# A change to a kernel

A Trainium2 kernel in raw Bass. Each change is traced through the code before it is run; then its result is given, and at the end why.

## The inputs

From the reference program:

~~~python
D_MODEL = 1024
BATCH = 1
SEQ = 512
DEPTH = 2
N_MIX_HEADS = 16
HEAD_DIM = D_MODEL // N_MIX_HEADS
N_HEADS_DIL = 6
DILATED_PAIRS = ((128, 1), (512, 4), (2048, 16))
N_HEADS_DIFF = 4
DIFF_QK_DIM = HEAD_DIM // 2
N_HEADS_SB = 6
D_MIX = (N_HEADS_DIL + N_HEADS_DIFF + N_HEADS_SB) * HEAD_DIM
IN_SIZES = (N_HEADS_DIL * HEAD_DIM,) * 3 + (N_HEADS_DIFF * 2 * DIFF_QK_DIM,) * 2 + (N_HEADS_DIFF * HEAD_DIM,) + (N_HEADS_SB * HEAD_DIM,) * 3
D_IN = sum(IN_SIZES)
D_FF = 2816
Q_BLOCK = 128
NORM_EPS = 1e-6
N_NORMS = 6
D_MIX_2 = D_MODEL
HG_WIDTH = D_MIX_2 // 2
HG_HEAD_DIM = 128
HG_HEADS = HG_WIDTH // HG_HEAD_DIM
HG_CHUNK = 64
NSA_WIDTH = D_MIX_2 - HG_WIDTH
NSA_HEAD_DIM = 64
NSA_HEADS = NSA_WIDTH // NSA_HEAD_DIM
NSA_KV_GROUPS = 2
NSA_HPG = NSA_HEADS // NSA_KV_GROUPS
CMP_BLOCK = 32
CMP_STRIDE = 16
CMP_HIDDEN = 128
SLC_BLOCK = 64
SLC_TOPK = 16
SLC_LOCAL = 2
WINDOW = 512
Q_BLOCK_2 = 64
N_BUCKETS = 32
MAX_DISTANCE = 128
ALPHA = (2.0 * DEPTH) ** 0.25
def setup_inputs(seed=0):
    out = dict(first_inputs(seed))
    for name, value in second_inputs(seed + 1).items():
        if name != "x":
            out[name + "_2"] = value
    return out
def setup_inputs(seed=0):
    import zlib
    import numpy as np
    out = dict(_drawn_inputs(seed))
    spreads = {}
    factors = {'diff_subln_gain': 3.321,
     'hg_lb_param_2': 4.544,
     'hg_norm_w_2': 8.0,
     'cmp_pos_k_2': 64.0,
     'cmp_pos_v_2': 47.011,
     'rel_bias_2': 8.0}
    for name, (base, spread) in spreads.items():
        noise = np.random.default_rng([zlib.crc32(name.encode()), seed]).standard_normal(out[name].shape)
        drawn = base * np.exp(spread * noise) if base else spread * noise
        out[name] = __import__('jax').numpy.asarray(drawn.astype(out[name].dtype))
    for name, factor in factors.items():
        out[name] = (out[name] * factor).astype(out[name].dtype)
    return out
~~~

## The kernel

This version passes the check below. Parts that the changes do not touch are left out, as marked.

~~~python
from contextlib import ExitStack
import math
import numpy as np
import concourse.bass as bass
from concourse import mybir
F32 = mybir.dt.float32
F32R = mybir.dt.float32r
BF16 = mybir.dt.bfloat16
ALU = mybir.AluOpType
ACT = mybir.ActivationFunctionType
AX_X = mybir.AxisListType.X
P = 128
S = 512
NT = S // P
# ... lines 15 to 29 left out
DH = 64
# ... lines 31 to 33 left out
HG = 4
NSA = 8
LEVELS = 7
# ... lines 37 to 40 left out
class Layout:
    def __init__(self, tensor, width):
        self.tensor, self.width, self.at = tensor, width, 0
    def take(self, n):
        a = self.at
        self.at += n
        assert self.at <= self.width, (self.at, self.width)
        return self.tensor[:, a:self.at]
def triangle(a):
    return [0, 512, 896, 1152][a]
def build(nc, t):
    ctx = ExitStack()
    with ctx:
        bank = [ctx.enter_context(nc.psum_tensor(f"bank{i}", [P, 512], F32)) for i in range(8)]
        base = -(-nc.sbuf_base // 64) * 64
        def at(name, floats, shape, dt=F32):
            n = int(np.prod(shape[1:])) * (2 if dt == BF16 else 4)
            assert base + 4 * floats + n <= nc.sbuf_usable_end, name
            return nc.alloc_sbuf_tensor_at(name, shape, dt, offset=base + 4 * floats)
        xT = at("xT", 0, [P, KD, S])
        yT = at("yT", 4096, [P, KD, S])
        hH = at("hH", 8192, [P, KD, S], F32R)
        hL = at("hL", 12288, [P, KD, S], F32R)
        ring = at("ring", 16384, [P, NSLOT, WIDE])
        wH = at("wH", 18432, [P, NSLOT, WIDE], F32R)
        wL = at("wL", 20480, [P, NSLOT, WIDE], F32R)
        work = at("work", 22528, [P, 3072])
        small = at("small", 25600, [P, 512])
        mats = at("mats", 26112, [P, 7, P])
        matsb = at("matsb", 27008, [P, 2, P], BF16)
        M = 27136
        guH = at("guH", M, [P, KF, S], F32R)
        guL = at("guL", M + KF * S, [P, KF, S], F32R)
        early = at("early", 8192, [P, KD, S])
        spareH = at("spareH", M + (2 * KF - 4) * S, [P, WIDE], F32R)
        spareL = at("spareL", M + (2 * KF - 2) * S, [P, WIDE], F32R)
        gfull = at("gfull", M + 2 * KF * S, [P, 2, S])
        MW = ((nc.sbuf_usable_end - base) // 4 - M - S) // 16 * 16
        spH = at("spH", M + 16 * S, [P, 2, 1280], F32R)
        spL = at("spL", M + 16 * S + 2560, [P, 2, 1280], F32R)
        negR = at("negR", M + MW - 2 * P, [P, 2, P], F32R)
        acc = at("acc", M + MW, [P, S])[:, :]
        mix = at("mix", M, [P, MW])
        projT = mix[:, 0:16 * S].rearrange("p (c s) -> p c s", c=16)
        nsem = {}
        def sem(name):
            nsem[name] = ctx.enter_context(nc.semaphore(name))
            return nsem[name]
# ... lines 89 to 129 left out
        o_taken = sem("o_taken")
        z_ready = sem("z_ready")
        z_abs = sem("z_abs")
        z_exp = sem("z_exp")
        z_ln = sem("z_ln")
        z_sp = sem("z_sp")
        z_cum = sem("z_cum")
        z_parts = sem("z_parts")
        z_w = sem("z_w")
        z_pv = sem("z_pv")
        d_sq = sem("d_sq")
        d_sum = sem("d_sum")
        d_rs = sem("d_rs")
        d_out = sem("d_out")
        y_done = sem("y_done")
        tile_done = sem("tile_done")
        early_out = sem("early_out")
        c_ready = sem("c_ready")
        w_in1 = sem("w_in1")
        win = sem("win")
        c_hid = sem("c_hid")
        c_act = sem("c_act")
        c_out = sem("c_out")
        c_done = sem("c_done")
        c_norm = sem("c_norm")
        c_zero = sem("c_zero")
        c_half = sem("c_half")
        c_turn = sem("c_turn")
        c_back = sem("c_back")
        f_act = sem("f_act")
        f_dve = sem("f_dve")
        k_turn = sem("k_turn")
        k_back = sem("k_back")
        suf_ready = sem("suf_ready")
        suf_exp = sem("suf_exp")
        kd_ready = sem("kd_ready")
        dec_ready = sem("dec_ready")
        dec_exp = sem("dec_exp")
        q_dec = sem("q_dec")
# ... lines 169 to 175 stand in the diff
        hsq = sem("hsq")
        hsum = sem("hsum")
        hrs = sem("hrs")
        hout = sem("hout")
        hmix = sem("hmix")
        silu_g = sem("silu_g")
        gate_ready = sem("gate_ready")
        sc = Layout(work, 3072)
        sq = sc.take(2 * S).rearrange("p (b s) -> p b s", b=2)
        lnv = sc.take(S)
        rs = sc.take(S)
        tmp = sc.take(2 * S).rearrange("p (b s) -> p b s", b=2)
        gnext = small[:, 344:352]
        rlog = small[:, 340:344]
        rcol = small[:, 336:340]
        NEG1, MEAN, HEAD_MEAN, NEG_FROM, IDENT, AFTER, MASK = range(7)
        onesD, blk64, negL, ident, negones = (mats[:, i, :] for i in (MEAN, HEAD_MEAN, NEG_FROM, IDENT, NEG1))
        def slot_sem(eng, n, i=0, per=0):
            eng.wait_ge(slot_in[n % NSLOT], i * (16 * per // NSLOT) + 16 * (n // NSLOT + 1))
        def landed(eng, n, i=0, per=0):
            eng.wait_ge(w_lo, i * per + (n + 1))
        spares = set()
        def parts_of(n, per=0):
            if per == 0 and n in spares:
                return spareH[:, :], spareL[:, :]
            return wH[:, n % NSLOT, :], wL[:, n % NSLOT, :]
        def product(eng, out, n, c0, c1, hi, lo, first, last, per=0):
            a, b = (v[:, c0:c1] for v in parts_of(n, per))
            eng.matmul(out, a, hi, start=first, stop=False)
            eng.matmul(out, a, lo, start=False, stop=False)
            return eng.matmul(out, b, hi, start=False, stop=last)
        def load(eng, n, src, width, i=0, per=0):
            if per or n >= NSLOT:
                eng.wait_ge(w_lo, i * per + (n - NSLOT + 1))
            eng.dma_start(ring[:, n % NSLOT, 0:width], src).then_inc(slot_in[n % NSLOT], 16)
        def stream(eng, layer, arr, first, count, n0, width):
            def src(k):
                return arr[bass.ds(layer, 1), bass.ds(k, 1), :, 0:width].rearrange("a b p n -> (a b p) n")
            loops = count // NSLOT
# ... lines 215 to 226 left out
        def hi(eng, n, width=WIDE, i=0, per=0):
# ... lines 228 to 233 left out
        def lo(eng, n, width=WIDE, i=0, per=0):
# ... lines 235 to 247 left out
        def add_squares(eng, r, m, i=0, per=0):
# ... lines 249 to 257 left out
            eng.tensor_tensor(acc, acc, sq[:, m % 2, :], ALU.add).then_inc(sq_used, 1)
        def sum_x_squares(eng, p):
            eng.wait_ge(xsq_ready, 8 * p + 8)
            eng.tensor_reduce(acc, yT[:, :, :].rearrange("p c s -> p s c"), AX_X, ALU.add).then_inc(xsq_summed, 1)
# ... lines 262 to 267 left out
        def pe_stat_in(eng, p, columns=False):
# ... lines 269 to 274 left out
        def act_root(eng, q, eps, on=6):
# ... lines 276 to 294 left out
        def rest(eng, h0, m, gains):
# ... lines 296 to 298 left out
            else:
                eng.scalar_tensor_tensor(hL[:, m, :], xT[:, m, :], gains[:, m:m + 1], hH[:, m, :],
                                         ALU.mult, ALU.subtract).then_inc(h_ready, 1)
        def scaled(eng, n, m, g):
            if n + m >= 2:
                eng.wait_ge(x_ready, n + m - 1)
            eng.scalar_tensor_tensor(tmp[:, m % 2, :], yT[:, m, :], g[:, m:m + 1], rs,
                                     ALU.mult, ALU.mult).then_inc(t_ready, 1)
        def moved(eng, n, m, b):
            eng.wait_ge(t_ready, n + m + 1)
            if b is None:
                eng.tensor_tensor(xT[:, m, :], xT[:, m, :], tmp[:, m % 2, :], ALU.add).then_inc(x_ready, 1)
            else:
                eng.tensor_scalar(xT[:, m, :], tmp[:, m % 2, :], b[:, m:m + 1], None, ALU.add).then_inc(x_ready, 1)
        def dve_post(eng, q, n, g, h0=None, gains=None, b=None):
# ... lines 314 to 322 left out
        def pair_of(eng, n, h0, banks=(0, 2)):
# ... lines 324 to 331 left out
        def pe_ffn(eng, c, n0, h0, free, stat=None):
# ... lines 333 to 381 left out
        def act_y(eng, r, n1, per_tile, m, i=0, per=0):
# ... lines 383 to 385 left out
        def dve_y(eng, r, m, i=0, per=0):
# ... lines 387 to 395 left out
        def act_silu(eng, c, n0, stat=None):
# ... lines 397 to 451 left out
        def dve_ffn(eng, c, n0, scaled):
            steps = 3 if scaled else 2
            with eng.Fori(0, KF // 2) as i:
                for k in range(2):
# ... lines 456 to 458 left out
                    if scaled:
                        eng.wait_ge(slots_done, i * 4 + (n0 + 2 * k + 1))
                        eng.tensor_tensor(tmp[:, k, :], bank[k][:, :], rs, ALU.mult).then_inc(g_scaled, 1)
                    eng.wait_ge(slots_done, i * 4 + (n0 + 2 * k + 2))
                    if scaled:
                        eng.tensor_tensor(full, up, rs, ALU.mult).then_inc(gsteps, 1)
# ... lines 465 to 468 left out
                    eng.tensor_tensor(full, tmp[:, k, :], up, ALU.mult).then_inc(gsteps, 1)
# ... lines 470 to 478 left out
        def pe_proj_T(eng, n0, a, z, banks, h0=None, stat=None):
# ... lines 480 to 498 left out
        def dve_proj_T(eng, j):
            eng.wait_ge(slots_done, (n_in + j if j < T_FIRST else late_slot(j - T_FIRST)) + 1)
            p = T_ORDER[j]
            eng.scalar_tensor_tensor(projT[:, p, :], bank[j % 3 if j < T_FIRST else 6][:, :], T_SCALES[p], rs,
                                     ALU.mult, ALU.mult).then_inc(tp_free, 1)
        def pe_late(eng, half):
            s, part = divmod(half, 2)
# ... lines 506 to 523 left out
        def pe_proj_N(eng, n0, banks, w=512, per=(2, 2, 2, 2), taken=None):
# ... lines 525 to 540 left out
        def dve_proj_N(eng, n0, banks, dst, w=512, slots=4, scale=None):
            eng.wait_ge(slots_done, n0 + slots)
            for b in range(NT):
                if scale is None:
                    eng.tensor_copy(dst[:, b, :], bank[banks[b]][:, 0:w]).then_inc(vp_free, 1)
                else:
                    eng.tensor_scalar(dst[:, b, :], bank[banks[b]][:, 0:w], scale[:, b:b + 1], None,
                                      ALU.mult).then_inc(vp_free, 1)
        V1 = yT[:, :, :].rearrange("p c s -> p (c s)").rearrange("p (b n) -> p b n", b=NT)
        sc = Layout(mix, MW)
# ... lines 551 to 581 left out
        def pe_soft(eng):
# ... lines 583 to 627 left out
            for u in range(len(units) + LAG + 1):
# ... lines 629 to 638 left out
                for half in late_halves(u):
                    pe_late(eng, half)
            mean_square(1)
            z_pair(eng, 0, (1, 3, 2))
        def dve_soft(eng):
            def post(u):
# ... lines 645 to 650 left out
                if n == 4:
                    for g in range(2):
                        second = prob[c + 2 + g][:, 0:w]
                        eng.tensor_scalar(second, second, stat[:, 34 + c + g:35 + c + g], negcol,
                                          ALU.mult, ALU.mult).then_inc(p_second, 1)
                for g in range(2):
                    mine, r = prob[c + g][:, 0:w], stat[:, 32 + c + g:33 + c + g]
                    if n == 4:
                        eng.wait_ge(p_second, 2 * (u - NT * DIL // 2) + g + 1)
                        eng.scalar_tensor_tensor(mine, mine, r, prob[c + 2 + g][:, 0:w],
                                                 ALU.mult, ALU.add).then_inc(p_norm, 1)
                    else:
                        eng.tensor_scalar(mine, mine, r, None, ALU.mult).then_inc(p_norm, 1)
            def take(pair):
                b = bank[HEADS_OUT][:, :]
                if pair < DIL // 2:
                    eng.wait_ge(o_hi, pair + 1)
                    eng.tensor_tensor(OUT_L[pair], b, OUT_H[pair], ALU.subtract).then_inc(o_taken, 1)
                else:
                    n = pair - DIL // 2
                    eng.wait_ge(d_rs, 2 * n + 2)
                    eng.scalar_tensor_tensor(dfull[:, n, :], b, subg, lnv, ALU.mult, ALU.mult).then_inc(o_taken, 1)
            for u in range(len(units) + LAG + 2):
# ... lines 674 to 677 left out
                if u < len(units):
                    pair, i = units[u]
                    w = (i + 1) * P
                    for k in range(first_map[u], len(maps)):
# ... lines 682 to 687 left out
                        eng.tensor_tensor_reduce(prob[k % PR][:, 0:w], bank[k % 4][:, 0:w],
                                                 tab1[:, 2 * pair + g, S - w:S], 1.0, 3.0e38, ALU.add, ALU.min,
# ... lines 690 to 702 left out
            def take(pair):
                eng.wait_ge(o_ready, pair + 1)
                b = bank[HEADS_OUT][:, :]
                if pair < DIL // 2:
                    eng.activation(OUT_H[pair], b, ACT.Copy).then_inc(o_hi, 1)
                else:
                    if pair > DIL // 2:
                        eng.wait_ge(d_sum, pair - DIL // 2)
                    eng.activation(dsq, b, ACT.Square).then_inc(d_sq, 1)
# ... lines 712 to 749 left out
        def z_pair(eng, pair, parts=(0, 1, 3, 2)):
# ... lines 751 to 800 left out
        def dve_stick(eng):
            def take(pair):
                eng.wait_ge(o_hi, DIL // 2 + pair + 1)
                eng.tensor_tensor(OUT_L[5 + pair], bank[7][:, :], OUT_H[5 + pair],
                                  ALU.subtract).then_inc(o_taken, 1)
            def softplus(h, a):
                c0, c1 = zcols(a, a * P, S)
                sp = softp[:, h % 2, triangle(a):triangle(a) + c1 - c0]
                eng.scalar_tensor_tensor(sp, zb(h, a)[:, c0:c1], 0.0, sp, ALU.max, ALU.add).then_inc(z_sp, 1)
# ... lines 810 to 849 left out
            def take(pair):
                eng.wait_ge(z_pv, 2 * pair + 2)
                eng.activation(OUT_H[5 + pair], bank[7][:, :], ACT.Copy).then_inc(o_hi, 1)
# ... lines 853 to 871 left out
        def pe_tile(eng, out, n0, per, m, made, parts_h, parts_l, qs=None):
            for q in range(per) if qs is None else qs:
                slot, pos = divmod(m * per + q, 8)
# ... lines 875 to 887 left out
        def pe_early1(eng, m, qs=None):
# ... lines 889 to 909 left out
        def dve_out1(eng):
            eng.wait_ge(early_out, KD)
            for m in range(KD):
                eng.wait_ge(*tile_end(n_out + A1, B1, m, KD - 1))
                eng.tensor_tensor(yT[:, m, :], bank[4 + m % 2][:, :], early[:, m, :], ALU.add).then_inc(y_done, 1)
# ... lines 915 to 931 left out
        def start_layer(block):
            names = sorted(nsem, key=lambda name: nsem[name].num)
            cuts = [0] + [names.index([n for n in names if n in found][k]) for k in (3, 6, 9)] + [len(names)]
            def clear(eng, quarter):
                mine = names[cuts[quarter]:cuts[quarter + 1]]
                first = 0
                for k in range(1, len(mine) + 1):
                    if k == len(mine) or nsem[mine[k]].num != nsem[mine[k - 1]].num + 1:
                        eng.sem_clear(range(nsem[mine[first]].num, nsem[mine[k - 1]].num + 1))
                        first = k
                for name in mine:
# ... lines 943 to 958 left out
        spares.add(2)
# ... lines 960 to 1030 left out
        with nc.Fori(0, DEPTH) as layer:
            with nc.Block() as block:
# ... lines 1033 to 1085 left out
                def _(dve):
                    sum_x_squares(dve, 0)
                    dve.wait_ge(par_in, 64)
                    dve.tensor_scalar(ghalf, gcol, 0.5, None, ALU.mult).then_inc(seq, 1)
                    dve.tensor_tensor(lamprod, lam_in[:, 0:64].rearrange("p (a n) -> p a n", a=2),
                                      lam_in[:, 64:128].rearrange("p (a n) -> p a n", a=2), ALU.mult).then_inc(seq, 1)
                    dve.wait_ge(seq, 2)
                    dve.tensor_reduce(lamtmp[:, 0:2], lamprod, AX_X, ALU.add).then_inc(seq, 1)
                    dve.tensor_scalar(subg, subg, small[:, 99:100], None, ALU.mult).then_inc(seq, 1)
# ... lines 1095 to 1100 left out
                    sum_x_squares(dve, 1)
                    dve.wait_ge(rs_ready, 3)
                    for j in range(T_FIRST):
                        dve_proj_T(dve, j)
                    dve.wait_ge(r_steps, 2)
                    dve_proj_N(dve, n_in + T_FIRST, V_BANKS[0], V1[:, :, 0:512], scale=rcol)
                    dve_proj_N(dve, n_in + T_FIRST + 4, V_BANKS[1], V1[:, :, 512:1024], scale=rcol)
                    dve.wait_ge(par_ready, 1)
                    dve.tensor_tensor(lamtmp[:, 4:5], lamtmp[:, 3:4], lamtmp[:, 2:3], ALU.subtract).then_inc(seq, 1)
                    dve.wait_ge(seq, 5)
                    dve.tensor_scalar(negcol, lamtmp[:, 4:5], lam_in[:, 128:129], None, ALU.subtract).then_inc(seq, 1)
                    dve.wait_ge(seq, 6)
                    dve.wait_ge(tab_in, 16)
                    dve_soft(dve)
                    dve_stick(dve)
                    dve_out1(dve)
                    dve_post(dve, 3, 8, gcol[:, 24:32], 16, gcol[:, 32:40])
                    sum_x_squares(dve, 2)
                    dve.wait_ge(rs_ready, 5)
                    dve_ffn(dve, 1, n_ffn1, True)
                    dve_ys(dve, 2)
                    dve_post(dve, 5, 16, ghalf[:, 40:48], 24, gnext)
                @block.gpsimd
                def _(pool):
                    pool_ffn(pool, n_ffn0)
                    los(pool, n_in + 2, n_out + 2)
                    pool_diff(pool)
                    los(pool, n_out + 2, n_ffn1 + 2)
                    pool_ffn(pool, n_ffn1)
                    lo(pool, n_next + 2)
            with nc.Block() as block:
                start_layer(block)
        HQ, HGT, NQ, KCM, VCM, KSL, KWI = 0, 4, 8, 12, 13, 14, 15
        yflat = yT[:, :, :].rearrange("p c s -> p (c s)")
        sc = Layout(mix, MW)
        sc.take(16 * S)
        forget_at = sc.at
        LF = sc.take(2048).rearrange("p (b n) -> p b n", b=NT)
        HV = sc.take(2048).rearrange("p (b n) -> p b n", b=NT)
# ... lines 1140 to 1146 stand in the diff
        g1, b1, g2, b2 = (small[:, 8 * n:8 * n + 8] for n in range(4))
        flags = sc.take(4)
        vg = sc.take(NT * VG).rearrange("p (b n) -> p b n", b=NT)
        gate = sc.take(NT * 24).rearrange("p (b n) -> p b n", b=NT)
        chid = sc.take(128).rearrange("p (k n) -> p k n", k=2)
        kcmp = sc.take(32)
        vcmp = sc.take(128)
        valid = sc.take(1)
        both_at = sc.at
        winK = sc.take(32 * NCMP).rearrange("p (i n) -> p i n", i=16)
        winV = sc.take(32 * NCMP).rearrange("p (i n) -> p i n", i=16)
        w1k = yflat[:, 0:2048].rearrange("p (i n) -> p i n", i=16)
        w1v = yflat[:, 2048:4096].rearrange("p (i n) -> p i n", i=16)
        sc.at = both_at
        kN = sc.take(2048).rearrange("p (b n) -> p b n", b=NT)
        kT = sc.take(2048).rearrange("p (h s) -> p h s", h=HG)
# ... lines 1163 to 1169 stand in the diff
        T2 = mix[:, t_at + 2048:t_at + 4096].rearrange("p (b n) -> p b n", b=NT)
        logA, logB = kT[:, 0, :], kT[:, 1, :]
        lbp0, lbp1 = T2[:, 2, :], T2[:, 3, :]
        E = yflat[:, 0:2048].rearrange("p (r n) -> p r n", r=2)
        QI = yflat[:, 3584:4096].rearrange("p (r s) -> p r s", r=4)
        KDE = yflat[:, 2048:3584].rearrange("p (b n) -> p b n", b=3)
        def wide(v):
            return v.unsqueeze(1).broadcast_to([P, NT, 512])
        def step(ins, count):
            ins.then_inc(count, 1)
        def dve_forget(eng):
            eng.wait_ge(slots_done, n_in2 + 3)
            step(eng.tensor_tensor(T1[:, 0, :], lbp1, lbp0, ALU.subtract), f_dve)
            dve_windows(eng, 1)
            eng.wait_ge(f_act, 3)
            step(eng.scalar_tensor_tensor(T1[:, 1, :], T1[:, 0, :], 0.0, T1[:, 1, :], ALU.max, ALU.add), f_dve)
            eng.wait_ge(f_dve, 2)
            step(eng.tensor_scalar(logB, T1[:, 1, :], flags[:, 1:2], None, ALU.mult), f_dve)
            step(eng.tensor_tensor(T1[:, 2, :], T1[:, 0, :], T1[:, 1, :], ALU.subtract), f_dve)
            eng.wait_ge(f_dve, 4)
            step(eng.tensor_scalar(logA, T1[:, 2, :], flags[:, 0:1], flags[:, 2:3], ALU.mult, ALU.add), f_dve)
            eng.wait_ge(f_dve, 5)
        def dve_forget_gates(eng):
            eng.wait_ge(f_act, 6)
            step(eng.scalar_tensor_tensor(T2, LF, 0.0, T1, ALU.min, ALU.subtract), f_dve)
            eng.wait_ge(f_dve, 6)
            step(eng.tensor_tensor(T2, T2, wide(logB), ALU.add), f_dve)
            eng.wait_ge(f_dve, 7)
            eng.wait_ge(c_hid, 1)
            step(eng.tensor_tensor(kN, T2, LF, ALU.subtract), f_dve)
            step(eng.tensor_tensor(T1, wide(logA), T2, ALU.subtract), f_dve)
            eng.wait_ge(f_dve, 9)
            step(eng.tensor_tensor(LF, wide(logA), T2, ALU.max), f_dve)
        def dve_forget_last(eng):
            eng.wait_ge(f_act, 10)
            eng.wait_ge(f_dve, 10)
            step(eng.tensor_tensor(LF, LF, T1, ALU.add), f_dve)
        def act_forget(eng, n):
            if n in (1, 2, 4, 5, 9):
# ... lines 1209 to 1234 left out
        def dve_windows(eng, kind):
            if kind == 0:
                eng.wait_ge(tp_free, 2)
            for dst, j, pos_ in ((winK, KCM, posk), (winV, VCM, posv))[kind:kind + 1]:
                for g in range(2):
                    lo = g * DH
                    src = projT[lo:lo + DH, j, :].rearrange("p (n i) -> p i n", i=16)
                    for odd in range(2):
                        out = dst[odd * DH:(odd + 1) * DH, :, g * NCMP:(g + 1) * NCMP]
                        for half in range(2):
                            at_pos = pos_[lo:lo + DH, 16 * half + odd:16 * half + odd + 15:2]
                            eng.tensor_tensor(out[:, 8 * half:8 * half + 8, :],
                                              src[:, odd:odd + 15:2, half:half + NCMP],
                                              at_pos.unsqueeze(2).broadcast_to([DH, 8, NCMP]),
                                              ALU.add).then_inc(win, 1)
# ... lines 1250 to 1291 left out
        def pe_turn(eng, j, kcs=range(KD)):
# ... lines 1293 to 1306 left out
                    mm = eng.transpose(bank[K_BANKS[h]][:, b * P:(b + 1) * P], kN[:, b, h * P:(h + 1) * P], ident)
                mm.then_inc(k_turn, 1)
        def pe_hgrn_suffix(eng):
            eng.wait_ge(f_dve, 11)
            eng.wait_ge(c_done, 5)
            eng.wait_ge(tp_free, 9)
            eng.wait_ge(span_in, 16)
            for b in range(3):
                eng.matmul(bank[SUF_BANKS[b]][:, :], mats[:, AFTER, :], LF[:, b, :],
                           start=True, stop=True).then_inc(suf_ready, 1)
        def act_hgrn_turn(eng):
            for h in range(HG):
                eng.wait_ge(k_turn, h + 1)
                if h == 0:
                    eng.wait_ge(f_dve, 10)
                eng.activation(kT[:, h, :], bank[K_BANKS[h]][:, :], ACT.Copy).then_inc(k_back, 1)
        def act_hgrn_suffix(eng):
            for b in range(3):
                eng.wait_ge(suf_ready, b + 1)
                eng.activation(KDE[:, b, :], bank[SUF_BANKS[b]][:, :], ACT.Exp).then_inc(suf_exp, 1)
        def dve_hgrn_keys(eng):
            for b in range(3):
                eng.wait_ge(suf_exp, b + 1)
                eng.tensor_tensor(KDE[:, b, :], KDE[:, b, :], kN[:, b, :], ALU.mult).then_inc(kd_ready, 1)
        HU = HG * NT
        def pe_hgrn(eng):
            eng.wait_ge(suf_exp, 3)
            eng.wait_ge(kd_ready, 3)
            eng.wait_ge(vp_free, 8)
            def decays(u):
                h, b = divmod(u, NT)
                if u:
                    eng.wait_ge(dec_exp, 2 * u)
                for half in range(2):
                    mm = eng.matmul(bank[half][:, :], LF[:, b, h * P:(h + 1) * P],
                                    span[:, half * 512:half * 512 + 512], start=True, stop=True)
                mm.then_inc(dec_ready, 1)
            def scores(u):
                h, b = divmod(u, NT)
                eng.wait_ge(q_dec, 2 * u + 2)
                eng.wait_ge(k_dec, u + 1)
                if u:
                    eng.wait_ge(a_mask, 2 * u)
                for l in range(LEVELS):
                    eng.matmul(bank[2 + l // 4][:, (l % 4) * P:(l % 4 + 1) * P], KL[:, u % 2, l, :],
                               QR[:, u % 2, l, :], start=True, stop=True, skip_group_check=True)
                eng.matmul(bank[3][:, 3 * P:4 * P], kT[:, h, b * P:(b + 1) * P],
                           projT[:, HQ + h, b * P:(b + 1) * P], start=True, stop=True,
                           skip_group_check=True).then_inc(a_ready, 1)
            def mean_square(h):
                eng.wait_ge(hsq, h + 1)
                eng.wait_ge(st_ready, min(3 * h + 6, 12))
                if h == HG - 1:
                    eng.wait_ge(hrs, 2 * h - 1)
                eng.matmul(bank[7][:, :], onesD, sq[:, h % 2, :], start=True, stop=True).then_inc(hsum, 1)
            def update(u):
                h, b = divmod(u, NT)
                if b == NT - 1:
                    return
                if b == 0 and h >= 2:
                    eng.wait_ge(hrs, 2 * h - 3)
                n = 3 * h + b
                if n:
                    eng.wait_ge(st_ready, n)
                eng.matmul(bank[7][:, 0:P], KDE[:, b, h * P:(h + 1) * P], HV[:, b, h * P:(h + 1) * P],
# ... lines 1372 to 1378 stand in the diff
                mm = eng.matmul(o, HV[:, b, h * P:(h + 1) * P], scs[:, u % 2, :], start=True,
                                stop=(b == 0), skip_group_check=True)
                if b:
                    n = 3 * h + b - 1
                    eng.wait_ge(st_ready, n + 1)
                    mm = eng.matmul(o, ST[:, n % 4, :], QI[:, u % 4, :], start=False, stop=True,
                                    skip_group_check=True)
                mm.then_inc(ho_ready, 1)
            decays(0)
            for u in range(HU + 2):
                if u < HU:
                    if u + 1 < HU:
                        decays(u + 1)
                    scores(u)
                    if u >= 7 and u % NT == NT - 1:
                        mean_square(u // NT - 1)
                    update(u)
                if 1 <= u <= HU:
                    output(u - 1)
                if u < 2 * LATE2:
                    pe_turn(eng, T2_EARLY + u // 2, range(4 * (u % 2), 4 * (u % 2) + 4))
            mean_square(HG - 1)
        LATE2 = 16 - T2_EARLY
        def late2_done(u):
            return u // 2 - 1 if u % 2 == 0 and 1 <= u // 2 <= LATE2 else None
        def act_hgrn(eng):
            for u in range(HU + 4):
                if u < HU:
                    eng.wait_ge(dec_ready, u + 1)
                    if u >= 2:
                        eng.wait_ge(q_dec, 2 * u - 2)
                        eng.wait_ge(k_dec, u - 1)
                        eng.wait_ge(st_ready, (u - 1) // NT * 3 + min((u - 1) % NT, 3))
                    for half in range(2):
                        eng.activation(E[:, u % 2, half * 512:half * 512 + 512], bank[half][:, :],
                                       ACT.Exp).then_inc(dec_exp, 1)
                if u >= 2 and (u - 2) % NT == NT - 1 and u - 2 < HU:
                    h = (u - 2) // NT
                    eng.wait_ge(ho_ready, 4 * (h + 1))
                    eng.activation(sq[:, h % 2, :], bank[4 + h % 2][:, :], ACT.Square).then_inc(hsq, 1)
                if late2_done(u) is not None:
                    act_turn(eng, T2_EARLY + late2_done(u))
                    n = n_in2 + T2_SLOT[T2_EARLY + late2_done(u)] + 2
                    hi(eng, n, width(n))
                if (u >= 8 and u % NT == 0) or u == HU + NT - 1:
                    h = min(u // NT - 2, HG - 1) if u < HU + NT - 1 else HG - 1
                    eng.wait_ge(hsum, h + 1)
                    eng.activation(lnv, bank[7][:, :], ACT.Ln, bias=EPS_RMS, scale=D / P).then_inc(hrs, 1)
                    eng.wait_ge(hrs, 2 * h + 1)
                    if h:
                        eng.wait_ge(hout, h)
# ... lines 1430 to 1435 stand in the diff
                eng.wait_ge(dec_exp, 2 * u + 2)
                if u >= 2:
                    eng.wait_ge(a_ready, u - 1)
                if u >= 4:
                    eng.wait_ge(ho_ready, u - 3)
# ... lines 1441 to 1453 stand in the diff
                if u < HU:
                    h, b = divmod(u, NT)
# ... lines 1456 to 1466 stand in the diff
                        if n >= 4:
                            eng.wait_ge(ho_ready, (n - 4) // 3 * NT + (n - 4) % 3 + 2)
                        if b == 0:
                            eng.tensor_copy(ST[:, n % 4, :], bank[7][:, 0:P]).then_inc(st_ready, 1)
                        else:
                            eng.wait_ge(st_ready, n)
# ... lines 1473 to 1493 stand in the diff
                    eng.wait_ge(hout, h + 1)
                    eng.wait_ge(silu_g, 4)
                    eng.tensor_tensor(full, tmp[:, h % 2, :], full, ALU.mult).then_inc(hmix, 1)
                elif part == 1:
                    eng.wait_ge(hmix, 3 * h + 1)
                    eng.tensor_copy(guH[:, HQ + h, :], full).then_inc(hmix, 1)
                else:
                    eng.wait_ge(hmix, 3 * h + 2)
# ... lines 1502 to 1508 stand in the diff
                if u >= 9 and (u - 9) % NT < 3:
                    gated((u - 9) // NT, (u - 9) % NT)
            for u in range(HU, HU + 8):
                if (u - 9) % NT < 3:
                    gated((u - 9) // NT, (u - 9) % NT)
        sc.at = both_at
        pslot = [sc.take(4 * S).rearrange("p (w g s) -> p w g s", w=2, g=2) for _ in range(2)]
        pslot.append(mix[:, span_at:span_at + 4 * S].rearrange("p (w g s) -> p w g s", w=2, g=2))
        probS = sc.take(4096)
        probC = projT[:, KCM:KCM + 2, :]
        pslot_c = sc.take(4 * P).rearrange("p (r m n) -> p r m n", r=2, m=2)
        st3 = sc.take(64)
        least, sums, recip = ([st3[:, 6 * (3 * k + r):6 * (3 * k + r) + 6] for r in range(3)] for k in range(3))
        pT = [probS.rearrange("p (w j s) -> p w j s", w=2, j=NT), yflat.rearrange("p (w j s) -> p w j s", w=2, j=NT)]
        NU = 4 * NT
        CMP, SLC, WIN = range(3)
        MADE = ((CMP, 0), (SLC, 1), (CMP, 1), (SLC, 0), (WIN, 1), (WIN, 0))
        READ = ((SLC, 1), (CMP, 0), (CMP, 1), (SLC, 0), (WIN, 1), (WIN, 0))
        WRITTEN = (2, 3, 3, 4, 5, 6)
        FREED = (3, 1, 3, 4, 5, 6)
        def cw(i):
            return 8 * i + 7
        def cmp_slot(u, g):
            hp, i = divmod(u, NT)
            at = 64 * (i % 2) + 32 * g
            return pslot_c[:, hp % 2, i // 2, at:at + cw(i)]
        def score_bank(w, g, m):
            if w == CMP:
                return bank[4][:, 64 * g:64 * g + m]
            return bank[2 * (w - 1) + g][:, 0:m]
        def pe_nsa(eng):
            eng.wait_ge(hout, 4)
            eng.wait_ge(tp_free, 16)
            def scores(u):
                hp, i = divmod(u, NT)
                n = (i + 1) * P
                for o, (w, g) in enumerate(MADE):
                    lo = g * DH
                    keys = (kcmp[lo:lo + DH, 0:cw(i)], projT[lo:lo + DH, KSL, 0:n], projT[lo:lo + DH, KWI, 0:n])[w]
# ... lines 1548 to 1551 left out
                    eng.matmul(score_bank(w, g, cw(i) if w == CMP else n), projT[lo:lo + DH, NQ + hp, i * P:(i + 1) * P],
                               keys, start=True, stop=True).then_inc(s_ready, 1)
# ... lines 1554 to 1573 left out
                o = bank[7]
                for w in range(2):
                    for j in range(NT):
                        for g in range(2):
                            lo = g * DH
                            eng.matmul(o[lo:lo + DH, j * P:S], vg[:, j, w * P + lo:w * P + lo + DH],
                                       pT[g][:, w, j, j * P:S], start=(w == 0 and j == 0), stop=False,
                                       skip_group_check=True)
                for i in (0, 2, 1, 3):
                    if i == 1:
                        mm.then_inc(c_half, 1)
                        eng.wait_ge(c_half, hp + 1)
                    for g in range(2):
                        lo, row = g * DH, 64 * (i % 2) + 32 * g
                        mm = eng.matmul(o[lo:lo + DH, i * P:(i + 1) * P], vcmp[row:row + cw(i), 0:DH],
                                        probC[row:row + cw(i), hp % 2, i // 2 * P:(i // 2 + 1) * P], start=False,
                                        stop=(i == NT - 1), skip_group_check=True)
                mm.then_inc(o_ready, 1)
            scores(0)
            scores(1)
            for u in range(NU):
                if u + 2 < NU:
                    scores(u + 2)
                turn(u, SLC)
                if u and u % NT == 0:
                    pv(u // NT - 1)
                turn(u, WIN)
                if u % NT == NT - 1:
                    turn_cmp(u // NT)
            pv(NSA // 2 - 1)
        def dve_gates(eng):
            eng.wait_ge(gate_ready, 1)
            g2d = gate.rearrange("p b n -> p (b n)")
            eng.tensor_scalar(g2d, g2d, 1.0, None, ALU.add).then_inc(p_rec, 1)
            eng.wait_ge(p_rec, 1)
            eng.reciprocal(g2d, g2d).then_inc(p_rec, 1)
            eng.wait_ge(p_rec, 2)
            eng.tensor_scalar(gate[:, 0, 0:8], gate[:, 0, 0:8], valid, None, ALU.mult).then_inc(p_rec, 1)
            eng.wait_ge(p_rec, 3)
# ... lines 1613 to 1619 stand in the diff
                eng.wait_ge(p_exp, 6 * u + 6)
                eng.reciprocal(recip[r], sums[r]).then_inc(p_rec, 1)
                eng.wait_ge(p_rec, 2 * u + 4)
                eng.tensor_tensor(recip[r].rearrange("p (g w) -> p g w", g=2), recip[r].rearrange("p (g w) -> p g w", g=2),
                                  gate[:, i, :].rearrange("p (w g h) -> p g w h", w=3, g=2)[:, :, :, hp],
                                  ALU.mult).then_inc(p_rec, 1)
                eng.wait_ge(p_rec, 2 * u + 5)
                at = 64 * (i % 2)
                both = pslot_c[:, hp % 2, i // 2, at:at + 64].rearrange("p (g n) -> p g n", g=2)[:, :, 0:cw(i)]
                eng.tensor_tensor(both, both, recip[r].rearrange("p (g w) -> p g w", g=2)[:, :, 0:1]
                                  .broadcast_to([P, 2, cw(i)]), ALU.mult).then_inc(c_norm, 1)
                for w in (SLC, WIN):
                    for g in range(2):
                        mine = pslot[r][:, w - 1, g, 0:n]
                        eng.tensor_scalar(mine, mine, recip[r][:, 3 * g + w:3 * g + w + 1], None,
                                          ALU.mult).then_inc(p_norm, 1)
            def back_cmp(hp):
                eng.wait_ge(c_turn, hp + 1)
                if hp >= 2:
                    eng.wait_ge(o_ready, hp - 1)
                eng.tensor_copy(probC[:, hp % 2, 0:2 * P], bank[7][:, 0:2 * P]).then_inc(c_back, 1)
            def take(hp):
                eng.wait_ge(o_hi, hp + 1)
                eng.tensor_tensor(hL[:, HG + hp, :], bank[7][:, :], hH[:, HG + hp, :], ALU.subtract).then_inc(o_taken, 1)
            for u in range(NU + 2):
                if u < NU:
                    hp, i = divmod(u, NT)
                    n, r = (i + 1) * P, u % 3
                    c0 = S - P - i * P + CMP_END
                    for o, (w, g) in enumerate(READ):
                        h = hp + 4 * g
                        m = cw(i) if w == CMP else n
                        bias = tab2[:, h, c0:c0 + 16 * (m - 1) + 1:16] if w == CMP else tab2[:, h, S - n:S]
                        out = cmp_slot(u, g) if w == CMP else pslot[r][:, w - 1, g, 0:m]
                        eng.wait_ge(s_ready, 6 * u + WRITTEN[o])
                        if w == CMP:
                            if hp >= 2:
                                eng.wait_ge(c_turn, hp - 1)
                        elif u >= 3:
                            eng.wait_ge(p_turn, 4 * (u - 3) + 2 * (w - 1) + g + 1)
                        eng.tensor_tensor_reduce(out, score_bank(w, g, m), bias, 1.0, 3.0e38,
                                                 ALU.add, ALU.min, least[r][:, 3 * g + w:3 * g + w + 1]).then_inc(p_max, 1)
# ... lines 1662 to 1668 left out
        def act_nsa(eng):
            def back(u):
                hp, i = divmod(u, NT)
# ... lines 1672 to 1679 left out
            def take(hp):
                eng.wait_ge(o_ready, hp + 1)
                eng.activation(hH[:, HG + hp, :], bank[7][:, :], ACT.Copy).then_inc(o_hi, 1)
# ... lines 1683 to 1696 left out
        def dve_sum(eng, q, n1, per_tile, m, i=0, per=0):
# ... lines 1698 to 1702 left out
            eng.scalar_tensor_tensor(y, x, ALPHA, bank[4 + m % 2][:, :], ALU.mult, ALU.add).then_inc(y_done, 1)
        def add_output(eng, q, m, i=0, per=0):
# ... lines 1705 to 1710 left out
            eng.tensor_tensor(acc, acc, y, ALU.add).then_inc(acc_steps, 1)
# ... lines 1712 to 1737 left out
        with nc.Fori(0, DEPTH) as layer:
            with nc.Block() as block:
                @block.sync
                def _(sp):
# ... lines 1742 to 1751 left out
                    sp.dma_start(mix[:, span_at:span_at + 2048], t["table2"]).then_inc(span_in, 16)
# ... lines 1753 to 1756 left out
                    sp.wait_ge(ho_ready, HU)
# ... lines 1758 to 1878 left out
def constants():
# ... lines 1880 to 1882 left out
    count = (dist <= 128).astype(np.int64) + (dist % 4 == 0) + (dist % 16 == 0)
    mult = np.where((dist >= 0) & (count > 0), count, 1)
    dil = [np.where((dist >= 0) & (count > 0), sl * dist - np.log(mult), BIG) for sl in alibi(DIL)]
# ... lines 1886 to 1920 left out
def laid_out(x, norm_gains, w_ffn_gate, w_ffn_up, w_ffn_down, w_in, w_out, diff_lambda, diff_subln_gain, **second):
# ... lines 1922 to 1942 left out
    a["lam"] = np.broadcast_to(np.concatenate([lam, tail], 2), (DEPTH, P, 129))
    gain = np.concatenate([diff_subln_gain] * 2, 1)[:, :, None]
    keep = np.broadcast_to(np.array([1.0 - i for i in init], np.float32).reshape(DEPTH, 1, 1), (DEPTH, P, 1))
# ... lines 1946 to 1951 left out
def bucket(n):
    exact = 16
    nf = np.maximum(n, 1).astype(np.float32)
    large = exact + (np.log(nf / np.float32(exact)) / np.float32(math.log(128 / exact)) * np.float32(16)).astype(np.int32)
    return np.where(n < exact, np.maximum(n, 0), np.minimum(large, 31))
def constants_2():
# ... lines 1958 to 1965 left out
    for l in range(LEVELS):
        half = (P // 2) >> l
        mid = u // (2 * half) * (2 * half) + half
        right = u >= mid
        span[:, l] = np.where(right, (s >= mid) & (s <= u), (s > u) & (s < mid))
        mask[:, l] = right & (s // (2 * half) == u // (2 * half)) & (s < mid)
# ... lines 1972 to 1974 left out
def laid_out_2(a, w_in_2, hg_lb_param_2, hg_norm_w_2, cmp_pos_k_2, cmp_w1_k_2, cmp_w2_k_2, cmp_pos_v_2,
# ... lines 1976 to 2004 left out
    a["flags"] = np.broadcast_to(np.array([[[0, 0, -BIG, 0]], [[1, -1, 0, 0]]], np.float32), (DEPTH, P, 4))
    a["lbp"] = np.broadcast_to(hg_lb_param_2.reshape(1, 1, DEPTH * 512), (DEPTH, P, DEPTH * 512))
# ... lines 2007 to 2020 left out
~~~

## The check

Each version is built for the chip and then run in the instruction-level simulator with its race detector on. The run must end, and the outputs must be finite and agree with the reference within bounds. A version can fail by a data race, a semaphore race, a deadlock, NaN or inf, wrong values, a read of memory that it has not written, or a refusal by the build. The simulator fills memory that was never written with NaN and refuses most reads of bytes that still belong to an earlier tile. The race detector takes semaphore waits and drains, with what follows from them, as order. Queue order serves between TensorE's matmuls and transposes, except in the row-tile case below; on another engine it does not order a compute instruction's write after an earlier compute instruction's read, whatever the distance. It also counts as data races, when nothing orders them, two engines on one PSUM bank and 32-partition quadrant, reads included; two matmuls from different row tiles of one tiling mode into one bank and quadrant; and two Pool instructions in which different Q7 cores both read or both write the same 16 partitions, the cores being counted from each operand's start partition. A wait on an engine's compute instruction covers its earlier compute instructions. Most reads of SBUF or PSUM bytes last written under another tensor's name are refused, padding included.

## Change 1, to the kernel above

~~~diff
--- before.py
+++ after.py
@@ -169,7 +169,6 @@
         k_dec = sem("k_dec")
         a_ready = sem("a_ready")
         a_mask = sem("a_mask")
-        a_sum = sem("a_sum")
         u_ready = sem("u_ready")
         st_ready = sem("st_ready")
         ho_ready = sem("ho_ready")
@@ -1140,7 +1139,8 @@
         tab2 = mix[:, forget_at:forget_at + NSA * S].rearrange("p (h s) -> p h s", h=NSA)
         span_at = sc.at
         span = sc.take(1024)
-        lmask = sc.take(1024)
+        level_at = sc.take(1024)
+        levels = at("levels", M + span_at + 1024, [P, 1024], mybir.dt.int32)
         par = sc.take(64 + 128 + 1)
         posk, posv, w2k, w2v = par[:, 0:32], par[:, 32:64], par[:, 64:128], par[:, 128:192]
         gwcol = par[:, 192:193]
@@ -1163,7 +1163,7 @@
         t_at = sc.at
         QR = sc.take(2 * LEVELS * P).rearrange("p (r l s) -> p r l s", r=2, l=LEVELS)
         KL = sc.take(1792).rearrange("p (r l s) -> p r l s", r=2, l=LEVELS)
-        AM = sc.take(1024)
+        sc.take(1024)
         scs = sc.take(256).rearrange("p (r s) -> p r s", r=2)
         ST = sc.take(512).rearrange("p (r s) -> p r s", r=4)
         T1 = mix[:, t_at:t_at + 2048].rearrange("p (b n) -> p b n", b=NT)
@@ -1372,7 +1372,7 @@
                            start=True, stop=True).then_inc(u_ready, 1)
             def output(u):
                 h, b = divmod(u, NT)
-                eng.wait_ge(a_sum, u + 1)
+                eng.wait_ge(a_mask, 2 * u + 2)
                 if b == 0 and h >= 2:
                     eng.wait_ge(hout, h - 1)
                 o = bank[4 + h % 2][:, b * P:(b + 1) * P]
@@ -1430,6 +1430,11 @@
                     eng.activation(rs, lnv, ACT.Exp, scale=-0.5).then_inc(hrs, 1)
         def dve_hgrn(eng):
             eng.wait_ge(k_back, 4)
+            def keys(u):
+                h, b = divmod(u, NT)
+                eng.tensor_tensor(KL[:, u % 2, :, :], E[:, u % 2, 0:LEVELS * P].rearrange("p (l s) -> p l s", l=LEVELS),
+                                  kT[:, h, b * P:(b + 1) * P].unsqueeze(1).broadcast_to([P, LEVELS, P]),
+                                  ALU.mult).then_inc(k_dec, 1)
             def queries(u):
                 h, b = divmod(u, NT)
                 q = projT[:, HQ + h, b * P:(b + 1) * P]
@@ -1441,13 +1446,16 @@
                 eng.tensor_tensor(QR[:, u % 2, :, :], E[:, u % 2, 0:LEVELS * P].rearrange("p (l s) -> p l s", l=LEVELS),
                                   q.unsqueeze(1).broadcast_to([P, LEVELS, P]), ALU.mult).then_inc(q_dec, 1)
                 eng.tensor_tensor(QI[:, u % 4, :], E[:, u % 2, LEVELS * P:8 * P], q, ALU.mult).then_inc(q_dec, 1)
+                keys(u)
             def head_out(h):
                 eng.wait_ge(hrs, 2 * h + 2)
                 if h >= 2:
                     eng.wait_ge(hmix, 3 * (h - 2) + 1)
                 eng.scalar_tensor_tensor(tmp[:, h % 2, :], bank[4 + h % 2][:, :], gwcol, rs,
                                          ALU.mult, ALU.mult).then_inc(hout, 1)
+            eng.memset(scs[:, :, :], 0.0).then_inc(c_zero, 1)
             queries(0)
+            eng.wait_ge(c_zero, 1)
             for u in range(HU + 1):
                 if u >= 8 and u % NT == 0:
                     head_out(u // NT - 2)
@@ -1456,11 +1464,14 @@
                     if u + 1 < HU:
                         queries(u + 1)
                     eng.wait_ge(a_ready, u + 1)
-                    if u:
-                        eng.wait_ge(a_sum, u)
+                    if u >= 2:
+                        eng.wait_ge(ho_ready, u - 1)
                     for half in range(2):
-                        eng.tensor_tensor(AM[:, half * 512:half * 512 + 512], bank[2 + half][:, :],
-                                          lmask[:, half * 512:half * 512 + 512], ALU.mult).then_inc(a_mask, 1)
+                        if half:
+                            eng.wait_ge(a_mask, 2 * u + 1)
+                        eng.copy_predicated(scs[:, u % 2, :].unsqueeze(1).broadcast_to([P, 4, P]),
+                                            levels[:, half * 512:half * 512 + 512].rearrange("p (l s) -> p l s", l=4),
+                                            bank[2 + half][:, :].rearrange("p (l s) -> p l s", l=4)).then_inc(a_mask, 1)
                     if b < NT - 1:
                         n = 3 * h + b
                         eng.wait_ge(u_ready, n + 1)
@@ -1473,21 +1484,8 @@
                             eng.scalar_tensor_tensor(ST[:, n % 4, :], ST[:, (n - 1) % 4, :],
                                                      E[:, u % 2, 1023:1024], bank[7][:, 0:P],
                                                      ALU.mult, ALU.add).then_inc(st_ready, 1)
-                    eng.wait_ge(a_mask, 2 * u + 2)
-                    if u >= 2:
-                        eng.wait_ge(ho_ready, u - 1)
-                    eng.tensor_reduce(scs[:, u % 2, :], AM.rearrange("p (l s) -> p s l", l=8), AX_X,
-                                      ALU.add).then_inc(a_sum, 1)
             head_out(HG - 1)
         def pool_hgrn(eng):
-            def keys(u):
-                h, b = divmod(u, NT)
-                eng.wait_ge(dec_exp, 2 * u + 2)
-                if u >= 2:
-                    eng.wait_ge(a_ready, u - 1)
-                eng.tensor_tensor(KL[:, u % 2, :, :], E[:, u % 2, 0:LEVELS * P].rearrange("p (l s) -> p l s", l=LEVELS),
-                                  kT[:, h, b * P:(b + 1) * P].unsqueeze(1).broadcast_to([P, LEVELS, P]),
-                                  ALU.mult).then_inc(k_dec, 1)
             def gated(h, part):
                 full = projT[:, HGT + h, :]
                 if part == 0:
@@ -1502,7 +1500,6 @@
                     eng.tensor_tensor(guH[:, HGT + h, :], full, guH[:, HQ + h, :], ALU.subtract).then_inc(hmix, 1)
             eng.wait_ge(k_back, 4)
             for u in range(HU):
-                keys(u)
                 if late2_done(u) is not None:
                     n = n_in2 + T2_SLOT[T2_EARLY + late2_done(u)] + 2
                     lo(eng, n, width(n))
@@ -1613,7 +1610,7 @@
         def dve_nsa(eng):
             eng.wait_ge(tab_in, 16)
             eng.memset(pslot_c[:, :, :, :], 0.0).then_inc(c_zero, 1)
-            eng.wait_ge(c_zero, 1)
+            eng.wait_ge(c_zero, 2)
             def post(u):
                 hp, i = divmod(u, NT)
                 n, r = (i + 1) * P, u % 3
~~~

### Trace

1. Hunks in the diff's order.
 - Semaphore `a_sum` is no longer created.
 - `lmask = sc.take(1024)` becomes `level_at = sc.take(1024)`, the same width. A new int32 tensor `levels` is placed with `at("levels", M + span_at + 1024, [P, 1024], mybir.dt.int32)`.
 - `AM` loses its name. Its 1024 floats are still taken, so `scs` and `ST` do not move.
 - `output` waits `a_mask` at 2u+2 in place of `a_sum` at u+1.
 - `keys` moves from Pool to the Vector engine and is called at the end of `queries`.
 - `scs` gets a memset counted on `c_zero`. The multiply into `AM` becomes two `copy_predicated` per u, from banks 2 and 3 into `scs`. The `tensor_reduce` goes.
 - Pool loses `keys` and its call.
 - `dve_nsa` waits `c_zero` at 2 instead of 1.

2. Removal of `a_sum`. The printed uses were the wait in `output`, the wait in `dve_hgrn` and the increment on the reduce, and all three are gone. `start_layer` finds its cuts by sorting `nsem` names, so one name fewer shifts nothing in the printed arithmetic. No printed use is left dangling.

3. Does `keys` on the Vector engine keep its order? `queries` waits `dec_exp` at 2u+2, `a_ready` at u-1 for u >= 2, and `ho_ready` at u-3 for u >= 4. The first two are exactly the waits the Pool version had. `KL[:, u % 2]` at u=2 overwrites the copy that `scores(0)` read; `a_ready` 1 comes from the last matmul of `scores(0)`, and a wait on it covers the earlier ones. `scores(u)` waits `k_dec` at u+1 and `act_hgrn` waits it at u-1, with the same total of 16. These close.

4. Does `KL` clobber live data? From `t_at`, `QR` spans floats 0 to 1791 and `KL` 1792 to 3583, over the end of T1 and part of T2. The last printed reader of T1 is `dve_forget_last`, which makes `f_dve` 11. `pe_hgrn_suffix` waits `f_dve` at 11, then `suf_ready`, `suf_exp` and the decays follow, and `dec_exp` comes from those. `queries` waits `dec_exp` before `keys`. That orders the earlier step-counted instructions.

5. `scs` buffers. Offset from `t_at` is 1792 + 1792 + 1024 = 4608, up to 4864. T1 and T2 end at 4096, so the memset touches neither. Its name is `mix`, as for the later reads. `eng.wait_ge(c_zero, 1)` stands before the loop, so the first predicated write comes after the zeros. In the printed code the second `c_zero` increment is the memset of `pslot_c`, which makes 2, and the wait there is now 2. That count agrees.

6. `scs` reuse. At u=2 the Vector engine waits `ho_ready` 1, so `output(0)` has finished reading slot 0. At u=15 it waits 14, which is `output(13)`, the last reader of slot 1. `output(u)` waits `a_mask` 2u+2, and two increments per u make 32 in all. The second half waits 2u+1 before writing the same slot as the first. Banks 2 and 3 are rewritten by `scores(u+1)` only after `a_mask` 2(u+1), which is both reads of trip u. This is likely no deadlock: `output(u-1)` is issued after `scores(u)`, which of `a_mask` needs only 2u, and of `ho_ready` the Vector engine at trip u needs only u-1.

7. Are the values right without a sum? In `constants_2`, level l selects pairs with `right`, equal block and `s < mid`. A pair s < u is split by exactly one level, so the selections do not overlap; the diagonal goes to the eighth slice, whose mask line is left out. Selected positions are the same for each u, so a slot's unselected elements keep the zeros of the memset. Float 1.0 seen as int32 is nonzero and 0.0 is zero, so the mask bits would serve as a predicate.

8. Legality of `copy_predicated`. It has one tensor input from PSUM and the mask from SBUF, which meets the Trainium skill's PSUM page: at most one tensor input of a Vector instruction may come from PSUM. Output is fp32 in SBUF, and all starts are at partition 0. The output repeats each element four times through a step of 0; the Trainium skill does not say how a Vector instruction treats a repeated destination. That stays an open risk, with no printed line deciding it.

9. Who writes `levels`, under that name? `mix` starts at M, so `levels` covers floats `span_at + 1024` to `span_at + 2047` of `mix`. The line that fills them is the unchanged `sp.dma_start(mix[:, span_at:span_at + 2048], t["table2"]).then_inc(span_in, 16)`. It writes 2048 floats: 1024 of `span` and 1024 of the former `lmask`. The destination is the tensor `mix`. No hunk touches that line, and no hunk adds a DMA or a copy into `levels`. Could a left-out line write it? The name `levels` arrives with this diff, and every added line is printed: the only two uses are its definition and the read in `copy_predicated`.

10. First read of it. At u=0, half=0, the Vector engine reads `levels[:, 0:512]` after `a_ready` 1. The bytes hold the right bits, but they were last written under `mix`. The check refuses most reads of bytes last written under another tensor's name. Does the passing code rely on such a read? The printed aliases go the other way: `early` has its own allocation over `hH`, `guH[:, HQ + h, :]` is written and read as `guH`, and the third `pslot` over the span is a slice of `mix` itself. The old `lmask` was also a slice of `mix`, so it matched its DMA. Now the read does not match, so it is refused in the first layer's first unit.

11. Space. `levels` lies inside the bytes of `mix` and `sc` takes the same totals as before, so nothing grows. The assertion in `at` holds, as the range lies within what `sc` has already taken from `mix`.

12. Ranking. The semaphore changes, the moved `keys` and the reuse of `scs` all close. What remains is the mask read under a new name over bytes that the `table2` DMA wrote as `mix`; it occurs on every schedule, before any wrong score could reach an output. Second comes the repeated destination, which could give a build refusal or wrong values but has no deciding line. The forecast is a refused read of another tensor's bytes at the first `copy_predicated`.

Verdict before the run: it reads memory that it has not written, or goes out of bounds (chance of passing: 7 in 100).

### Result

The version was refused by the build.

~~~text
AssertionError: CopyPredicated output 0 (mix_70): the access pattern [[25552, 128], [0, 4], [1, 128]] ([step, count] pairs, steps in elements) names some elements more than once. No semaphore wait can go between two writes of one instruction, and bass does not define which of them stays (an accumulating DMA loses additions). Name each element once, or split the instruction into several, each waiting for the one before to complete.
  line 2014, in kernel: build(nc, t)
  line 1830, in build: @block.vector
  line 1844, in _: dve_hgrn(dve)
  line 1472, in dve_hgrn: eng.copy_predicated(scs[:, u % 2, :].unsqueeze(1).broadcast_to([P, 4, P]),
~~~

## Trying a fix

Step 8's repeated destination is what the message refuses: `[0, 4]` is the `[P, 4, P]` broadcast over the four levels, and 25552 is the row of `mix`. Separate copies, each awaiting its predecessor, are needed. Steps 9 and 10's `levels` read would follow, so it is mended too.

~~~diff
--- before.py
+++ after.py
@@ -170,4 +170,5 @@
         a_ready = sem("a_ready")
         a_mask = sem("a_mask")
+        a_step = sem("a_step")
         u_ready = sem("u_ready")
         st_ready = sem("st_ready")
@@ -1140,6 +1141,5 @@
         span_at = sc.at
         span = sc.take(1024)
-        level_at = sc.take(1024)
-        levels = at("levels", M + span_at + 1024, [P, 1024], mybir.dt.int32)
+        lmask = sc.take(1024)
         par = sc.take(64 + 128 + 1)
         posk, posv, w2k, w2v = par[:, 0:32], par[:, 32:64], par[:, 64:128], par[:, 128:192]
@@ -1164,4 +1164,5 @@
         QR = sc.take(2 * LEVELS * P).rearrange("p (r l s) -> p r l s", r=2, l=LEVELS)
         KL = sc.take(1792).rearrange("p (r l s) -> p r l s", r=2, l=LEVELS)
+        levels = at("levels", M + sc.at, [P, 1024], mybir.dt.int32)
         sc.take(1024)
         scs = sc.take(256).rearrange("p (r s) -> p r s", r=2)
@@ -1456,5 +1457,6 @@
             eng.memset(scs[:, :, :], 0.0).then_inc(c_zero, 1)
             queries(0)
-            eng.wait_ge(c_zero, 1)
+            eng.tensor_copy(levels[:, :], lmask).then_inc(c_zero, 1)
+            eng.wait_ge(c_zero, 2)
             for u in range(HU + 1):
                 if u >= 8 and u % NT == 0:
@@ -1467,10 +1469,12 @@
                     if u >= 2:
                         eng.wait_ge(ho_ready, u - 1)
-                    for half in range(2):
-                        if half:
+                    for level in range(8):
+                        half, k = divmod(level, 4)
+                        if k:
+                            eng.wait_ge(a_step, 6 * u + 3 * half + k)
+                        elif half:
                             eng.wait_ge(a_mask, 2 * u + 1)
-                        eng.copy_predicated(scs[:, u % 2, :].unsqueeze(1).broadcast_to([P, 4, P]),
-                                            levels[:, half * 512:half * 512 + 512].rearrange("p (l s) -> p l s", l=4),
-                                            bank[2 + half][:, :].rearrange("p (l s) -> p l s", l=4)).then_inc(a_mask, 1)
+                        eng.copy_predicated(scs[:, u % 2, :], levels[:, level * P:(level + 1) * P],
+                                            bank[2 + half][:, k * P:(k + 1) * P]).then_inc(a_mask if k == 3 else a_step, 1)
                     if b < NT - 1:
                         n = 3 * h + b
@@ -1611,5 +1615,5 @@
             eng.wait_ge(tab_in, 16)
             eng.memset(pslot_c[:, :, :, :], 0.0).then_inc(c_zero, 1)
-            eng.wait_ge(c_zero, 2)
+            eng.wait_ge(c_zero, 3)
             def post(u):
                 hp, i = divmod(u, NT)
~~~

Each copy now names its 128 outputs once and waits for its predecessor; `a_mask` still rises twice per unit and `a_step` six times. `levels` is written under its own name in the space `AM` left, after `k_back` has ordered the reads of `T2` there, and `dec_exp` orders the `table2` load. The third `c_zero` increment is counted. What remains uncertain is the int32 conversion, operand rules of `copy_predicated`, and likely safe left-out users. A pass is favoured. Chance of passing: 77 in 100.

The patched version was refused by the build.

~~~text
AssertionError: SBUF tensor levels_5326 offset=219928 not aligned to 32
  line 2018, in kernel: build(nc, t)
  line 1166, in build: levels = at("levels", M + sc.at, [P, 1024], mybir.dt.int32)
  line 59, in at: return nc.alloc_sbuf_tensor_at(name, shape, dt, offset=base + 4 * floats)
~~~

### A second try, on top of the first

The build now gets past line 1472's refusal unseen: it stops earlier, at line 1166, so the first cause is neither confirmed nor refuted. The first patch fell short in placement. `at` puts `levels` at `base + 4 * (M + sc.at)`, 219928 bytes, and 219928 is 24 past a multiple of 32. `base` is a multiple of 64 and 4 * 27136 is 1696 * 64, so `sc.at` is 6 past a multiple of 8; slices of `mix` never needed more. A repair can skip two floats before the tensor. The space is there: with the skip, `levels`, `scs` and `ST` end at 219936 + 4096 + 1024 + 2048 = 227104. Without it they ended at 227096 inside `mix`, whose end is a multiple of 64, hence at least 227136.

~~~diff
--- before.py
+++ after.py
@@ -1164,4 +1164,5 @@
         QR = sc.take(2 * LEVELS * P).rearrange("p (r l s) -> p r l s", r=2, l=LEVELS)
         KL = sc.take(1792).rearrange("p (r l s) -> p r l s", r=2, l=LEVELS)
+        sc.take(-sc.at % 8)
         levels = at("levels", M + sc.at, [P, 1024], mybir.dt.int32)
         sc.take(1024)
~~~

The skip puts `levels` at 219936, a multiple of 32, and shifts `scs` and `ST` by eight bytes, which fp32 operands allow. Every printed order stays as it was, and the later phase restarts from `both_at`. The eight single-level copies and the int32 conversion are now built for the first time, so an operand rule, a mask dtype rule or a left-out user of these bytes may still refuse. With the counts closed, a pass is favoured. Chance of passing: 78 in 100.

The patched version passed the check.

The patched version passed, though not run on a chip, so the patch cures the fault. The passing run does not test the `levels` write alone. The patch gives up the four-level copy: it needs eight copies per unit, one extra conversion and `a_step`. That no left-out line uses the bytes of `levels` in between rests on the passing run, not on printed code. "The build now gets past line 1472's refusal" is false: line 1166 stopped it first. "Each copy" that "waits for its predecessor" excludes level 0, which starts the other slot.

## Why change 1 failed

The build settles this from the access pattern alone: one instruction may name each output element once, because no semaphore wait can go between two of its writes. Masks that select disjoint pairs do not alter what the pattern names. Before the change, the multiply gave every level its own place in `AM`, and `tensor_reduce` named each element of `scs` once. A tensor that `at` places by offset in SBUF, as here, must also start on a multiple of 32 bytes.

On a chip. The build refuses this version, so no program exists and nothing reaches a chip.

The trace in hindsight. Step 8 met the deciding operand and left it as "an open risk, with no printed line deciding it." Step 7 had treated selections that do not overlap as enough for the values. The Trainium skill's DMA page says that a DMA's destination should name each element once. That rule is for DMAs, but its reason, that no wait fits between two writes of one transfer, applies equally to one Vector instruction, and the check lists refusal by the build.

Step 12 ranked wrongly: the build comes before any simulated read, so a refusal had to be weighed first. The fault of steps 9 and 10, `levels` read over bytes that the `table2` DMA writes as `mix`, was never reached in a run. It follows from the check's stated rule, and the patched version does not have it, since it writes `levels` under its own name. Step 6's count of 32 for `a_mask` also holds for the patched version, where `a_step` counts the other copies.

To carry over. When a change folds several slices into one destination by broadcasting the output of an instruction, look in the output's access pattern for a step of 0 with a count above 1, or for rows that overlap, before reasoning about values: a mask that makes the writes disjoint does not make the pattern name each element once. Weigh build refusals ahead of faults that need the simulator to run.
